# A change to a kernel

A Trainium2 kernel in Tile. Each change is traced through the code before it is run; then its result is given, and at the end why.

## The inputs

From the reference program:

~~~python
D_MODEL = 1024
BATCH = 1
SEQ = 512
DEPTH = 1
D_FF = 2816
A_WIDTH = 512
A_GROUPS = 8
A_GROUP_DIM = A_WIDTH // A_GROUPS
CHUNK = 128
B_HEADS = 8
B_QK_DIM = 64
B_V_DIM = 2 * B_QK_DIM
B_WIDTH = B_HEADS * B_V_DIM
ROPE_THETA = 500000.0
ROT_DIM = B_QK_DIM // 4
Q_BLOCK = 128
NORM_EPS = 1e-6
LN_EPS = 1e-5
COL_SIZES = (D_MODEL, D_MODEL, 2 * A_WIDTH,
             B_HEADS * 2 * B_QK_DIM, B_HEADS * 2 * B_QK_DIM, B_WIDTH)
IN_COLS = sum(COL_SIZES)
COL_SPLITS = tuple(int(c) for c in np.cumsum(COL_SIZES)[:-1])
_first_inputs = first_inputs
_narrow_inputs = first_inputs
D_SSM = 512
SSM_GROUP = 16
N_SSM_GROUPS = D_SSM // SSM_GROUP
SSM_STATE = 64
D_ATTN = D_MODEL - D_SSM
HEAD_DIM = 64
N_Q_HEADS = D_ATTN // HEAD_DIM
N_KV_HEADS = 2
Q_PER_KV = N_Q_HEADS // N_KV_HEADS
KV_DIM = N_KV_HEADS * HEAD_DIM
D_IN = D_SSM + D_ATTN + 2 * KV_DIM
WINDOW = 128
BLOCK = 128
N_BUCKETS = 32
MAX_DISTANCE = 128
CONV_WIDTH = 3
N_MOD = 6
EPS = 1e-6
NEG_INF = -1e30
def setup_inputs(seed=0):
    out = dict(first_inputs(seed))
    for name, value in second_inputs(seed + 1).items():
        if name != "x":
            out[name + "_2"] = value
    return out
def setup_inputs(seed=0):
    import zlib
    import numpy as np
    out = dict(_drawn_inputs(seed))
    spreads = {}
    factors = {'a_ln_gain': 4.415,
     'a_ln_bias': 4.485,
     'b_lambda_q1': 53.12,
     'norm1_w_2': 4.799,
     'lam_re_2': 64.0,
     'lam_im_2': 38.496,
     'log_dt_2': 45.56,
     'ssm_b_re_2': 48.976,
     'ssm_b_im_2': 52.64,
     'ssm_c_re_2': 53.52,
     'ssm_c_im_2': 51.296,
     'b_glu_2': 8.0,
     'q_norm_w_2': 8.0,
     'k_norm_w_2': 8.0,
     'sinks_2': 189.535,
     'out_norm_ssm_2': 6.604,
     'out_norm_attn_2': 6.439,
     'norm2_w_2': 4.353,
     'conv_b_2': 8.0}
    for name, (base, spread) in spreads.items():
        noise = np.random.default_rng([zlib.crc32(name.encode()), seed]).standard_normal(out[name].shape)
        drawn = base * np.exp(spread * noise) if base else spread * noise
        out[name] = jnp.asarray(drawn.astype(out[name].dtype))
    for name, factor in factors.items():
        out[name] = (out[name] * factor).astype(out[name].dtype)
    return out
~~~

## The kernel

This version passes the check below. Parts that the changes do not touch are left out, as marked.

~~~python
import math
from collections import deque
from contextlib import ExitStack
import numpy as np
import concourse.bass as bass
import concourse.tile as tile
from concourse import mybir
from concourse._compat import with_exitstack
from concourse.masks import make_identity
F32 = mybir.dt.float32
F32R = mybir.dt.float32r
I32 = mybir.dt.int32
# ... lines 13 to 17 left out
P = 128
S = 512
D = 1024
DFF = 2816
NFF = DFF // P
# ... lines 23 to 43 left out
def hybrid_blocks_kernel(ctx: ExitStack, tc: tile.TileContext, A: dict, out: bass.AP):
    nc = tc.nc
    A = {k: (v[0] if v.shape[0] == 1 and len(v.shape) > 1 else v) for k, v in A.items()}
# ... lines 47 to 50 left out
    rp = ctx.enter_context(tc.tile_pool(name="raw", bufs=3))
    wp = ctx.enter_context(tc.tile_pool(name="split", bufs=3))
# ... lines 53 to 55 left out
    V, SC, G, T = nc.vector, nc.scalar, nc.gpsimd, nc.tensor
    count = [0]
    def nm(s):
        count[0] += 1
        return f"{s}_{count[0]}"
    def slot(d=F32):
        n = nm("a")
        return apool.tile([P, 512], d, tag="a", name=n)
# ... lines 64 to 69 left out
    def const(shape, name, d=F32):
        return cp.tile(shape, d, tag=name, name=name)
    def dram(shape, name):
# ... lines 73 to 78 stand in the diff
            s.left, s.tiles = [], {}
# ... lines 80 to 92 stand in the diff
        def pump(s, most=3):
            while s.nraw < len(s.raws):
                src, (a, b), own = s.raws[s.nraw]
                if own is not None:
                    if s.first[s.nraw] > s.nsplit + own:
# ... lines 98 to 100 left out
                    s.tiles[s.nraw] = t
# ... lines 102 to 105 left out
                n = nm("raw")
                t = rp.tile([P, 2048], F32, tag="raw", name=n)
                v = t[:, : a * b].rearrange("p (a b) -> p a b", b=b)
                if isinstance(src, list):
                    n = a // len(src)
                    for i, part in enumerate(src):
                        nc.sync.dma_start(v[:, i] if n == 1 else v[:, n * i : n * i + n], part)
                else:
                    nc.sync.dma_start(v, src)
# ... lines 115 to 121 stand in the diff
            if any(r not in s.tiles for r in rids):
                s.finish()
            assert all(r in s.tiles for r in rids), (rid, s.nraw, s.live)
            raw = tuple(s.tiles[r] for r in rids) if several else s.tiles[rid]
            if fn is not None:
                fn(raw)
                s.ready[s.nsplit] = None
            else:
                v = view(raw)
                a, b = (4, 256) if isinstance(v, list) else (len(v), 512) if several else v.shape[1:]
                n = nm("w")
                hi = wp.tile([P, 1024], F32R, tag="hi", name=n + "h")
                lo = wp.tile([P, 1024], F32R, tag="lo", name=n + "l")
                hi = hi[:, : a * b].rearrange("p (a b) -> p a b", b=b)
                lo = lo[:, : a * b].rearrange("p (a b) -> p a b", b=b)
                if isinstance(v, list):
                    parts = [(q, *(t[:, :, P * g : P * g + P].rearrange("p k (j h) -> p k j h", j=8) for t in (hi, lo)))
                             for g, q in enumerate(v)]
                elif several:
                    parts = [(q, hi[:, i], lo[:, i]) for i, q in enumerate(v)]
# ... lines 142 to 146 left out
                def rest():
# ... lines 148 to 157 left out
        def used(s, rid):
            for r in rid if isinstance(rid, tuple) else (rid,):
                s.left[r] -= 1
                if s.left[r] == 0:
                    s.live -= s.raws[r][2] is None
                    del s.tiles[r]
            s.pump()
        def finish(s):
            while s.rest:
                s.rest.popleft()()
        def ahead(s, n=2):
            s.finish()
            while s.nsplit < len(s.units):
                have = sum(1 for i in range(s.ntaken, s.nsplit) if s.units[i][2] is None)
                if have >= n:
                    break
                s.split()
        def take(s, keep=2):
            while s.units[s.ntaken][2] is not None:
                if s.ntaken >= s.nsplit:
                    s.split()
                s.ntaken += 1
            if s.ntaken >= s.nsplit:
                s.split()
            s.finish()
# ... lines 183 to 190 stand in the diff
        return w[r0 : r0 + nk * P, c0 : c0 + nc_].rearrange("(k p) c -> p k c", p=P)
    def add_cols(w, c0, ncols, also=None, fillers=None):
        for c in range(c0, c0 + ncols, 256):
            r = ws.raw(kview(w, 0, 8, c, 256), (8, 256))
            for j in range(2):
                ws.unit(r, lambda t, j=j: t[:, :, j * P : (j + 1) * P],
                        also=also and not j and (lambda t, i=(c - c0) // 256: also(t, i)))
            if fillers:
                add_mod(fillers.popleft())
    def add_slab(w, c0, ncols=512, r0=0, nk=8, kpu=2, also=None):
        kpr = 2048 // ncols
        for k in range(0, nk, kpr):
            n = min(kpr, nk - k)
            r = ws.raw(kview(w, r0 + k * P, n, c0, ncols), (n, ncols))
            for j in range(0, n, kpu):
                ws.unit(r, lambda t, j=j: t[:, j : j + kpu, :], also=also and (lambda t, k=k, j=j: also(t[:, j : j + kpu], k + j)))
# ... lines 207 to 221 left out
    def add_pairs(wa, a0, wb, b0, fillers=(), start=False, also=None):
        fillers = deque(fillers)
        for p in range(NFF // 2):
            if start and p == 0:
                for j in range(2):
                    for w, c in ((wa, a0), (wb, b0)):
                        ws.unit(ws.raw(kview(w, 0, 8, c + j * P, P), (8, P)), lambda t: t)
                continue
            ra = ws.raw(kview(wa, 0, 8, a0 + p * 256, 256), (8, 256))
            rb = ws.raw(kview(wb, 0, 8, b0 + p * 256, 256), (8, 256))
            for j in range(2):
                for i, r in enumerate((ra, rb)):
                    ws.unit(r, lambda t, j=j: t[:, :, j * P : (j + 1) * P],
                            also=(lambda t, i=i: also(t, i)) if also and p == 0 and j == 1 else None)
            for _ in range(2):
                if fillers:
                    add_mod(fillers.popleft())
        return fillers
    def add_mod(it):
        cg, k = it
        r = ws.raw(A["w_mod_2"][k * P : (k + 1) * P, cg * 2048 : (cg + 1) * 2048].rearrange("p (a b) -> p a b", b=512), (4, 512))
        ws.unit(r, fn=lambda t, cg=cg, k=k: mod_step(t, cg, k))
    def add_down(w, fillers=()):
        fillers = deque(fillers)
        for r_ in range(2):
            for k in range(0, NFF, 4):
                n = min(4, NFF - k)
                r = ws.raw(kview(w, k * P, n, r_ * 512, 512), (n, 512))
                for j in range(0, n, 2):
                    ws.unit(r, lambda t, j=j: t[:, j : j + 2, :])
                if fillers:
# ... lines 253 to 258 stand in the diff
        def blk(r, c, j0, n):
            return v[r][:, j0 : j0 + n, c * 512 : c * 512 + 512]
        chunks = [(0, 4), (4, 4), (8, 3)]
        units = [(0, j, min(2, JP - j)) for j in range(0, JP, 2)]
        main = []
        for q in ORDER:
            add = {"q1": (0, 1), "q5": (1, 1), "q6": (1, 0)}.get(q)
# ... lines 266 to 281 stand in the diff
                        side_ids[j] = ids
                also = None
                if q == "q3":
                    also = lambda ts, js=js: [nc.gpsimd.dma_start(t, blk(0, 1, i, 1)[:, 0], accum_op=ALU.add) for t, i in zip(ts, js)]
                ws.unit(side_ids[j] if q == "q7" else ids, lambda ts: ts, also=also)
    side_ids = {}
    def pair_order(i):
        return ("q1", "q5", "q6", "q3", "q7", "q2", "q4") if i else ("q1", "q2", "q5", "q6", "q7", "q3", "q4")
    HALF = (NFF - 2) // 2
    GROUPS = HALF // 2
    class Sums:
        def __init__(s, name, w, c0):
            n = HALF * P
            s.blk = {(r, c): w[512 * r : 512 * r + 512, c0 + 2 * P + c * n : c0 + 2 * P + c * n + n] for r in range(2) for c in range(2)}
            s.t = {k: dram([512, n], f"{name}_t{k}") for k in range(1, 5)}
        def of(s, q):
            return {"q1": s.blk[0, 0], "q2": s.blk[1, 0], "q3": s.blk[1, 1], "q4": s.t[4], "q5": s.t[1], "q6": s.t[2], "q7": s.t[3]}[q]
        def phases(s):
            b, t = s.blk, s.t
            for adds, pairs in ((False, ((1, b[0, 0]), (3, b[1, 1]))), (True, ((1, b[0, 1]), (3, b[0, 1]))), (False, ((2, t[1]),)),
                                (True, ((2, b[1, 1]),)), (False, ((4, t[2]),)), (True, ((4, b[1, 0]),))):
                ops = []
                for to, src in pairs:
                    for r in range(0, 512, P):
                        if adds:
                            ops.append(lambda o=t[to][r : r + P], i=src[r : r + P]: nc.gpsimd.dma_start(o, i, accum_op=ALU.add))
                        else:
                            ops.append(lambda o=t[to][r : r + P], i=src[r : r + P]: nc.sync.dma_start(o, i))
                yield ops
    def sums_beside(*sums):
# ... lines 312 to 330 stand in the diff
    w_in = A["w_in"]
    add_cols(w_in, 2048, 512)
    for c0 in (2560, 3072, 3584, 4096, 4608, 5120, 5632):
        add_slab(w_in, c0)
        add_mod(mods.popleft())
    add_mod(mods.popleft())
# ... lines 337 to 339 left out
    add_cols(A["b_w_proj"], 0, 1024, fillers=mods)
    add_cols(A["w_out"], 0, 1024, fillers=mods)
    add_fast_pairs(gate2, A["ffn2_w_gate"], 0, up2, A["ffn2_w_up"], 0, mods)
    assert not mods
    add_down(A["ffn2_w_down"])
    add_slab(A["w_in_2"], 1024, 256, kpu=4, also=lambda v, k: shift_rows("kv", v, k, 0))
    for i in range(2):
        add_slab(A["w_in_2"], 512 + 256 * i, 256, kpu=4, also=lambda v, k, i=i: shift_rows(("q", i), v, k, 0))
    add_cols(A["w_in_2"], 0, 512, also=lambda v, i: shift_rows(("u", i), v, 0, 0))
    last = add_half(A["w_out_2"], 512, most=3)
# ... lines 350 to 356 stand in the diff
        ws.finish()
        for _ in range(n):
            while sides:
# ... lines 360 to 362 left out
                except StopIteration:
                    sides.popleft()
    def drain():
        while sides:
            tick()
# ... lines 368 to 384 left out
    def load_cols(specs, name, eng=nc.gpsimd):
        rows = slot()
        at, n = {}, 0
        for key, src, r, halves in specs:
# ... lines 389 to 417 left out
    first = load_cols([("ffn1_norm", rows_of("ffn1_norm"), 8, False)], "colsN", nc.sync)
# ... lines 419 to 426 left out
        for _ in range(n):
# ... lines 428 to 433 left out
    st = {}
    def mm(p, a, b, first, last):
        T.matmul(p, a, b, start=first, stop=last)
# ... lines 437 to 444 left out
    waiting = deque()
    def later(fn):
        waiting.append(fn)
        while len(waiting) > 1:
            waiting.popleft()()
    def flush():
        while waiting:
            waiting.popleft()()
    def sumsq(m, src, scale=1.0, before=None, eng=None):
# ... lines 454 to 457 left out
        SC.activation(q, src, AF.Square, scale=scale)
        def rest():
# ... lines 460 to 464 left out
    def new_x(m, gain, src, to, scale=1.0, eng=None):
        h, l = slot(F32R), slot(F32R)
        SC.activation(h, src, AF.Copy, scale=gain)
        to[0][m], to[1][m] = h, l
# ... lines 469 to 476 left out
        SC.activation(h, src, AF.Copy, scale=scale)
        V.scalar_tensor_tensor(l, src, scale, f32(h), ALU.mult, ALU.subtract)
        return h, l
    def steps(*fns):
        def gen():
            for f in fns:
                f()
                yield
        sides.append(gen())
    def nop():
# ... lines 487 to 510 left out
    def rsqrt_small(dst, src, scale, which=0):
        SC.activation(dst, src, AF.Sqrt, bias=eps_t[:, which : which + 1], scale=scale)
        V.reciprocal(dst, dst)
    def interleaved(pa, pb, wa, wb, hook, after=False):
# ... lines 515 to 526 left out
    def woven_pair(hook):
        wa, wb = ws.take(1), ws.take(1)
# ... lines 529 to 531 left out
    def pair_layer(n, done, ticks, last, begin=0, mid=None):
        for i in range(begin, n):
            if i == n - 1:
                last()
            if i == 0:
                wa = ws.take(0 if mid else 1)
                wb = ws.take(0 if mid else 1)
                pa, pb = ps(), ps()
                interleaved(pa, pb, wa, wb, mid)
                ws.ahead(2)
                tick(ticks)
            else:
                prs = []
                for _ in range(2):
                    w = ws.take()
                    p = ps()
                    for k in range(8):
                        mmw(p, w[0][:, k], w[1][:, k], xh[k], xl[k], k == 0, k == 7)
                        if k == 3:
                            ws.finish()
                            if ticks > 1:
                                tick()
                    prs.append(p)
                    tick(max(1, ticks - 1))
                pa, pb = prs
            done(i, pa, pb)
    def cols_layer(n, done, src_h, src_l, ticks=1, mid=None):
        for i in range(0, n, 2):
            pair = []
            if i == 0:
                wa = ws.take(1)
                wb = ws.take(1)
# ... lines 564 to 585 left out
    def slab_layer(done, ticks=1):
# ... lines 587 to 601 left out
    def half_layer(n, src_h, src_l, done, ticks=1, mid=None):
# ... lines 603 to 619 left out
    class Down:
        def __init__(s, hid):
            s.hid, s.parts = hid, {}
        def start(s):
            s.ahead(0, 0, 2)
        def ahead(s, rnd, k, n):
            for _ in range(n):
                if k >= NFF:
                    rnd, k = rnd + 1, 0
                if rnd < 2 and (rnd, k) not in s.parts:
                    s.parts[rnd, k] = split_act(s.hid[k])
                k += 1
    def down_layer(down, token_major, done, ticks=1):
        parts = down.parts
        for rnd in range(2):
            pt = [ps() for _ in range(4)]
            for u in range(NFF // 2):
                w = ws.take()
                down.ahead(rnd, 2 * u + 2, 4 if u == NFF // 2 - 1 else 2)
                order = [(kk, t) for kk in range(2) for t in range(4)]
                if u == NFF // 2 - 1:
                    order = [(kk, t) for t in range(4) for kk in range(2)]
                for kk, t in order:
                    k = 2 * u + kk
                    h, l = parts[rnd, k]
                    if token_major:
                        mmx(pt[t], h[:, t * P : (t + 1) * P], l[:, t * P : (t + 1) * P], w[0][:, kk], w[1][:, kk],
                            k == 0, k == NFF - 1)
                    else:
                        mmw(pt[t], w[0][:, kk, t * P : (t + 1) * P], w[1][:, kk, t * P : (t + 1) * P], h, l,
                            k == 0, k == NFF - 1)
                    if u == NFF // 2 - 1 and kk == 1:
                        done(rnd, t, pt[t])
                    if (kk, t) == order[3]:
                        ws.finish()
                del parts[rnd, 2 * u], parts[rnd, 2 * u + 1]
                tick(ticks)
    class FastPairs:
# ... lines 658 to 664 stand in the diff
                        10: [lambda: s.cut("q4")]}
        def source(s, q, k):
            t, at = {"q1": (s.x[k], 0), "q2": (s.x[k + 4], 0), "q4": (s.x[k + 4], 1), "q6": (s.x[k], 0), "q7": (s.x[k], 1),
                     "q5": (s.g[k], 1), "q3": (s.g[k], 0)}[q]
            return t[:, 256 * at : 256 * at + 256]
        def cut(s, q):
            for k in range(4):
                src = s.source(q, k)
                p = s.parts[q, k] = slot(F32R)
                SC.activation(p[:, :256], src, AF.Copy)
                s.half.append((p, src))
        def cut_rest(s):
            while s.half:
                p, src = s.half.popleft()
                V.tensor_tensor(p[:, 256:], src, f32(p[:, :256]), ALU.subtract)
# ... lines 680 to 685 left out
        def s2(s, k):
            e = s.x[k][:, :256]
            V.tensor_tensor(e, s.g[k][:, 256:], e, ALU.subtract)
# ... lines 689 to 691 left out
        def run(s, ticks, last):
            at = 0
            for i in range(GROUPS):
                bank, kept = {}, {}
                for q in pair_order(i):
                    for j in range(2):
# ... lines 698 to 700 left out
                        while s.late and s.late[0][0] <= at:
                            s.late.popleft()[1]()
                        small_work = s.beside.pop(at, [])
                        if q == "q2":
                            b = bank["x", j] = ps()
                        elif q in ("q1", "q5"):
                            b = bank["y" if q == "q1" else "z", j] = ps()
                        else:
                            b = bank["z" if q == "q3" else "y", j]
                        fresh = q in ("q1", "q2", "q5")
                        for f in small_work:
                            f()
                        for k in range(4):
                            for a in range(2):
                                p = s.parts[q, k]
                                h, l = p[:, :256], p[:, 256:]
                                wh, wl = w[0][:, 4 * a + k], w[1][:, 4 * a + k]
                                for n, (v, u) in enumerate(((wh, h), (wh, l), (wl, h))):
                                    T.matmul(b[:, 256 * a : 256 * a + 256], v, u, start=fresh and k == 0 and a == 0 and n == 0,
                                             stop=k == 3 and n == 2, skip_group_check=True)
                            if k == 1:
# ... lines 722 to 727 stand in the diff
            while s.late:
                s.late.popleft()[1]()
        def evict(s, at, i, q, j, b, kept):
            m = 2 + 2 * i + j
            def keep(key):
                def f():
                    o = kept[key, j] = slot()
                    SC.copy(o, b)
# ... lines 736 to 748 stand in the diff
                "q7": [out("q5", m + HALF, 1, ALU.subtract, True)], "q4": [last]}[q])
    def ffn(next_gain, ticks, mid=None, fast=None):
        hid = [None] * NFF if fast else []
# ... lines 752 to 757 left out
        def gate_up(i, pg, pu):
# ... lines 759 to 765 left out
            while held:
                gate_up_1(*held.pop(0))
        def gate_up_1(pg, pu):
# ... lines 769 to 771 left out
            SC.activation(g, g, AF.Silu)
            V.tensor_tensor(u, pu, r, ALU.mult)
            V.tensor_tensor(u, u, g, ALU.mult)
            hid.append(u)
        def first(k):
# ... lines 777 to 782 left out
        def normed(k):
            xn[k] = slot()
            V.scalar_tensor_tensor(xn[k], x[k], C[fast][:, k : k + 1], st["r"], ALU.mult, ALU.mult)
            if k == 3:
                layer.cut("q1")
            if k == 1:
# ... lines 789 to 795 stand in the diff
            SC.activation(o, t[:, :256], AF.Silu)
            def rest():
                V.tensor_tensor(o, t[:, 256:], o, ALU.mult)
            return rest
        down = Down(hid)
        if fast:
            xn = [None] * 8
            layer = FastPairs(xn, halves)
            pairs = [woven_pair(first), woven_pair(normed)]
            tick()
            def scaled(t):
                V.tensor_tensor(t[0], t[0], r, ALU.mult)
                SC.activation(t[0], t[0], AF.Silu)
                V.tensor_tensor(t[1], t[1], r, ALU.mult)
            r = st["r"]
            steps(*[nop] * 16)
            for i in range(2):
                t = [slot(), slot()]
                for o, p in zip(t, pairs[i]):
# ... lines 815 to 825 stand in the diff
        def done(rnd, t, p):
            m = 4 * rnd + t
            if m == 4:
                warm_sqrt()
            n = slot()
            V.scalar_tensor_tensor(n, p, 0.5, x[m], ALU.mult, ALU.add)
            x[m] = n
            new_x(m, C[next_gain][:, m : m + 1], n, (xh, xl))
            if m == 7:
                flush()
        down_layer(down, False, done)
# ... lines 837 to 842 left out
    def sin_cos(sin, cos, a):
        SC.activation(sin, a, AF.Sin)
        SC.activation(cos, a, AF.Abs)
        SC.activation(cos, cos, AF.Sin, scale=-1.0, bias=halfpi)
    E = {}
# ... lines 848 to 871 left out
        for key, g in (("q", gq), ("k", gk)):
# ... lines 873 to 918 left out
        for half in range(2):
# ... lines 920 to 922 left out
        for half in range(2):
# ... lines 924 to 943 left out
    def prep_cols():
# ... lines 945 to 955 left out
        cb = A["conv_b_2"].rearrange("(k p) -> k p", p=P)
# ... lines 957 to 960 left out
        for _ in range(16):
# ... lines 962 to 973 left out
    def prep_bias():
        rb = slot()
# ... lines 976 to 984 left out
        for b, lo, hi in t5_runs():
# ... lines 986 to 1078 left out
        for half in range(2):
# ... lines 1080 to 1187 left out
    modT = const([P, 48], "modT")
# ... lines 1189 to 1238 left out
    def shift_rows(key, v, k0, c, pool=True):
        if not pool:
            a = part[key] = slot()
            for k in range(8):
                if k:
                    V.scalar_tensor_tensor(a[:, 0:256], v[:, k], modT[:, c + k : c + k + 1], a[:, 0:256], ALU.mult, ALU.add)
                else:
                    V.tensor_scalar(a[:, 0:256], v[:, k], modT[:, c : c + 1], None, ALU.mult)
            return
        for k in range(k0, k0 + v.shape[1], 2):
            b = slot()
            G.tensor_tensor(b.rearrange("p (k c) -> p k c", c=256), v[:, k - k0 : k - k0 + 2],
                            modT[:, c + k : c + k + 2].unsqueeze(2).broadcast_to([P, 2, 256]), ALU.mult)
            if k == 0:
                part[key] = b
            else:
                G.tensor_tensor(part[key], part[key], b, ALU.add)
        if k == 6:
            G.tensor_tensor(part[key][:, 0:256], part[key][:, 0:256], part[key][:, 256:512], ALU.add)
# ... lines 1258 to 1269 left out
        SC.activation(xh[m], p, AF.Copy, scale=gain)
# ... lines 1271 to 1301 left out
    drain()
# ... lines 1303 to 1324 left out
        SC.activation(v, p, AF.Gelu, scale=rc[:, t : t + 1])
# ... lines 1326 to 1356 left out
    def qk_slab(which, half):
# ... lines 1358 to 1360 left out
        def done(t, p):
            z, q = slot(), slot()
            SC.activation(z, p, AF.Copy, scale=rc[:, t : t + 1])
            SC.activation(q, z, AF.Square)
            later(lambda: V.tensor_reduce(ssq[:, t], q.rearrange("p (h d) -> p h d", d=64), AX.X, ALU.add))
            zs.append(z)
# ... lines 1367 to 1376 left out
        def trans():
            dst = qT if which == "q" else kT
            col = E["gv"][:, 0:1] if which == "q" else E["gv"][:, 1:2]
# ... lines 1380 to 1409 left out
    for half in range(2):
        for h in range(4):
            vh[4 * half + h] = slot()
        def done(t, p, half=half):
            for h in range(4):
                o = vh[4 * half + h][:, t * P : (t + 1) * P]
                i = p[:, h * P : (h + 1) * P]
                if h % 2:
                    SC.activation(o, i, AF.Copy, scale=rc[:, t : t + 1])
                else:
                    V.tensor_scalar(o, i, rc[:, t : t + 1], None, ALU.mult)
        slab_layer(done, 2)
    drain()
# ... lines 1423 to 1499 left out
        for _, h in fin:
            finish(h)
            outs.append((0, h))
        for _ in range(4):
# ... lines 1504 to 1511 left out
    def gate(lst):
        def done(i, p):
            g = slot()
            V.tensor_tensor(g, p, r, ALU.mult)
            SC.activation(g, g, AF.Tanh, scale=0.5)
            lst.append(g)
        return done
# ... lines 1519 to 1524 left out
    def done_b(i, p):
# ... lines 1526 to 1528 left out
        SC.activation(h, gb[i], AF.Copy)
# ... lines 1530 to 1533 left out
    cols_layer(8, done_b, ybh, ybl, mid=lambda k: tick() if k < 7 else drain())
# ... lines 1535 to 1540 left out
        new_x(i, C["ffn2_norm"][:, i : i + 1], n, (xh, xl))
        if i == 7:
            flush()
# ... lines 1544 to 1549 stand in the diff
        h = slot()
        V.tensor_tensor(h, x[m], r, ALU.mult)
        a, b, l = slot(F32R), slot(), slot(F32R)
        SC.activation(a, h, AF.Identity, scale=scale[:, m : m + 1], bias=shift[:, m : m + 1])
        if m % 2:
            V.tensor_scalar(b, h, scale[:, m : m + 1], shift[:, m : m + 1], ALU.mult, ALU.add)
        else:
            SC.activation(b, h, AF.Identity, scale=scale[:, m : m + 1], bias=shift[:, m : m + 1])
        later(lambda: V.tensor_tensor(l, b, f32(a), ALU.subtract))
        st["h"][0].append(a)
        st["h"][1].append(l)
    def use_modulated():
        flush()
        xh[:], xl[:] = st["h"]
    u_d = dram([32, 16, 8, 64], "u_d")
    s5 = {}
    def load_s5(key, src, n):
        three = len(src.shape) == 3
        s5[key] = []
# ... lines 1569 to 1575 left out
    def slab256(done, by_k=False, mid=None):
# ... lines 1577 to 1645 left out
    qss, qz, q2 = {}, {}, [None] * 4
    def q_half(half):
        qss[half] = const([P, 4, 4], f"qss{half}")
        qz[half] = [slot(), slot()]
        def done(t, p):
            z = qz[half][t // 2][:, (t % 2) * 256 : (t % 2) * 256 + 256]
            V.scalar_tensor_tensor(z, p[:, 0:256], st["rc"][:, t : t + 1], qs[:, 256 * half : 256 * half + 256], ALU.mult, ALU.add)
            q = slot()
            SC.activation(q[:, 0:256], z, AF.Square)
            later(lambda: V.tensor_reduce(qss[half][:, t], heads_view(q, 4), AX.X, ALU.add))
# ... lines 1656 to 1692 left out
    def sc2(n, i):
        h0 = 4 * (i // 2) + i % 2
        rows = slice(64 * (i % 2), 64 * (i % 2) + 64)
        lo = 0 if n else P
# ... lines 1697 to 1713 left out
    def tr2(n, i):
# ... lines 1715 to 1718 left out
        lo = 0 if n else 1
# ... lines 1720 to 1727 left out
    def pv2(n, i):
# ... lines 1729 to 1732 left out
        lo = 0 if n else 1
# ... lines 1734 to 1773 left out
        for r_, key in ((0, "er"), (1, "ei")):
# ... lines 1775 to 1849 left out
    drain()
# ... lines 1851 to 1853 left out
    drain()
# ... lines 1855 to 1890 left out
    drain()
# ... lines 1892 to 1900 left out
    drain()
# ... lines 1902 to 1905 left out
        SC.activation(t, p, AF.Tanh, scale=0.5, bias=E["hb"][:, i : i + 1])
# ... lines 1907 to 1913 left out
    def done_o3(i, p):
# ... lines 1915 to 1919 left out
        while held:
            i, p = held.pop(0)
            t = slot()
            V.scalar_tensor_tensor(t, p, modT[:, 16 + i : 17 + i], st["rs"], ALU.mult, ALU.mult)
            V.tensor_tensor(t, t, x[i], ALU.add)
            x[i] = t
            new_x(i, E["scale2"][:, i : i + 1], t, (xh, xl), eng=G if i < 6 else V)
# ... lines 1927 to 1935 left out
    def x_tokens(cg, t):
        p = ps()
        for m in range(4):
            T.transpose(p[:, m * P : (m + 1) * P], x[4 * cg + m][:, t * P : (t + 1) * P], ident)
        xt[cg, t] = slot()
# ... lines 1941 to 1962 stand in the diff
        if k == 5:
            ws.finish()
        if k == 6:
            st["r"] = norm_rows(st["rc"])
# ... lines 1967 to 1995 stand in the diff
            V.tensor_tensor(g, e, o, ALU.subtract)
            V.tensor_tensor(e[:, 256:], e[:, :256], e[:, 256:], ALU.subtract)
            V.tensor_tensor(g[:, :256], g[:, 256:], g[:, :256], ALU.subtract)
        def begin(s, n):
            for _ in range(n):
                if not s.todo:
                    return
                q, j = s.todo.popleft()
                t, at = {"q1": (hid[2 * j], 0), "q5": (s.g[j], 1), "q6": (hid[2 * j], 0), "q3": (s.g[j], 0),
                         "q7": (hid[2 * j], 1), "q2": (hid[2 * j + 1], 0), "q4": (hid[2 * j + 1], 1)}[q]
                src = t[:, 256 * at : 256 * at + 256]
                p = slot(F32R)
                SC.activation(p[:, :256], src, AF.Copy)
                s.parts[q, j] = p
                s.half.append((p, src))
        def end(s):
            while s.half:
                p, src = s.half.popleft()
                V.tensor_tensor(p[:, 256:], src, f32(p[:, :256]), ALU.subtract)
        def ahead(s, n):
            s.begin(n)
            s.end()
        def run(s):
            bank = {k: [ps() for _ in range(2)] for k in ("y", "x", "z")}
            kept = {}
            late = deque()
# ... lines 2022 to 2036 left out
            def c12(t):
                o = kept["v"][t]
                V.tensor_tensor(o, bank["z"][t], o, ALU.subtract)
                put(0, t, 1, o)
            def c22(t):
                o = kept["q5"][t]
                V.tensor_tensor(o, o, bank["y"][t], ALU.subtract)
                put(1, t, 1, o)
            def c21(t):
                o = slot()
                V.tensor_tensor(o, bank["y"][t], E["g2"][0], ALU.mult)
                V.tensor_tensor(xt[0, 2 + t], xt[0, 2 + t], o, ALU.add)
            def s2(j):
                e = hid[2 * j][:, :256]
                V.tensor_tensor(e, s.g[j][:, 256:], e, ALU.subtract)
            for q in ORDER:
                b = {"q2": "x", "q4": "x", "q5": "z", "q3": "z"}.get(q, "y")
                if q == "q4":
                    bank["x"] = [ps() for _ in range(2)]
                banks = bank[b]
# ... lines 2057 to 2063 stand in the diff
                            late.popleft()()
                    order = [(i, t) for i in js for t in range(2)]
                    if j + 2 >= JP or (q == "q4" and j + 4 >= JP):
# ... lines 2067 to 2085 stand in the diff
                             "q2": [lambda: c11(0), lambda: c11(1)],
                             "q5": [lambda: keep("q5", "z")],
                             "q6": [lambda: keep("v", "y")],
                             "q3": [lambda: c12(0), lambda: c12(1)],
                             "q7": [lambda: c22(0), lambda: c22(1), lambda: c21(0), lambda: c21(1)],
                             "q4": []}[q])
            for t in range(2):
                o = slot()
                V.tensor_tensor(o, bank["x"][t], E["g2"][0], ALU.mult)
# ... lines 2095 to 2102 stand in the diff
        'b_lambda_q2', 'b_lambda_k2', 'b_subln', 'b_w_proj', 'w_out', 'ffn2_norm', 'ffn2_w_gate', 'ffn2_w_up',
        'ffn2_w_down', 'c_2', 'w_mod_2', 'b_mod_2', 'norm1_w_2', 'w_in_2', 'lam_re_2', 'lam_im_2', 'log_dt_2',
        'ssm_b_re_2', 'ssm_b_im_2', 'ssm_c_re_2', 'ssm_c_im_2', 'ssm_d_2', 'w_glu_2', 'b_glu_2', 'q_norm_w_2',
        'k_norm_w_2', 'rel_bias_2', 'sinks_2', 'out_norm_ssm_2', 'out_norm_attn_2', 'w_out_2', 'norm2_w_2',
        'w_up_2', 'conv_w_2', 'conv_b_2', 'w_down_2']
_OUTS = [((1, 512, 1024), 'float32')]
def kernel(**inputs):
# ... lines 2110 to 2121 left out
    for i, (shape, dtype) in enumerate(_OUTS):
# ... lines 2123 to 2129 left out
~~~

## The check

Each version is built for the chip and then run in the instruction-level simulator with its race detector on. The run must end, and the outputs must be finite and agree with the reference within bounds. A version can fail by a data race, a semaphore race, a deadlock, NaN or inf, wrong values, a read of memory that it has not written, or a refusal by the build. The simulator fills memory that was never written with NaN and refuses most reads of bytes that still belong to an earlier tile. Tile gives a tile its slot at its first write; tiles of one tag take their slots in the order in which the code first writes them, while other ready work may be reordered; a deadlock over slots is found when the kernel is built.

## Change 1, to the kernel above

~~~diff
--- before.py
+++ after.py
@@ -73,6 +73,11 @@
         return dp.tile(shape, F32, tag=name, name=name)
     def f32(t):
         return t.bitcast(F32)
+    class Tiles:
+        def __init__(s, tiles):
+            s.t = tiles
+        def __getitem__(s, at):
+            return s.t[at[1] // 4][:, at[1] % 4 * P : at[1] % 4 * P + P]
     class Stream:
         def __init__(s):
             s.raws, s.units, s.first = [], [], []
@@ -80,13 +85,16 @@
             s.nraw = s.nsplit = s.ntaken = s.live = 0
             s.ready = {}
             s.rest = deque()
-            s.beside, s.pace = deque(), 1
+            s.beside, s.pace, s.many = deque(), 1, 1
+            s.slow, s.begun = set(), {}
         def raw(s, src, shape, own=None):
             s.raws.append((src, shape, own))
             s.left.append(0)
             s.first.append(len(s.units))
             return len(s.raws) - 1
-        def unit(s, rid, view=None, fn=None, also=None):
+        def unit(s, rid, view=None, fn=None, also=None, slow=False):
+            if slow:
+                s.slow.add(len(s.units))
             s.units.append((rid, view, fn, also))
             for r in rid if isinstance(rid, tuple) else (rid,):
                 s.left[r] += 1
@@ -115,7 +123,24 @@
                 s.tiles[s.nraw] = v
                 s.live += 1
                 s.nraw += 1
+        def begin_slow(s, n):
+            rid, view, _, _ = s.units[n]
+            v = view(s.tiles[rid])
+            hi, lo = [slot(F32R) for _ in range(2)], [slot(F32R) for _ in range(2)]
+            for a in range(2):
+                h, l = (t[a].rearrange("p (k c) -> p k c", c=P) for t in (hi, lo))
+                SC.activation(h, v[:, 4 * a : 4 * a + 4], AF.Copy)
+                SC.activation(l, f32(h), AF.Copy, scale=-1.0)
+                nc.gpsimd.dma_start(l, v[:, 4 * a : 4 * a + 4], accum_op=ALU.add)
+            s.begun[n] = (Tiles(hi), Tiles(lo))
+            s.used(rid)
         def split(s):
+            if s.nsplit in s.slow:
+                if s.nsplit not in s.begun:
+                    s.begin_slow(s.nsplit)
+                s.ready[s.nsplit] = s.begun.pop(s.nsplit)
+                s.nsplit += 1
+                return
             rid, view, fn, also = s.units[s.nsplit]
             several = isinstance(rid, tuple)
             rids = rid if several else (rid,)
@@ -183,8 +208,11 @@
             w = s.ready.pop(s.ntaken)
             s.ntaken += 1
             s.ahead(keep)
-            if s.beside and s.ntaken % s.pace == 0:
-                s.beside.popleft()()
+            if s.nsplit in s.slow and s.nsplit not in s.begun and s.units[s.nsplit][0] in s.tiles:
+                s.begin_slow(s.nsplit)
+            if s.pace and s.ntaken % s.pace == 0:
+                for _ in range(min(s.many, len(s.beside))):
+                    s.beside.popleft()()
             return w
     ws = Stream()
     def kview(w, r0, nk, c0, nc_):
@@ -253,6 +281,7 @@
                     add_mod(fillers.popleft())
         assert not fillers
     JP = NFF // 2
+    JO = (0, 6, 1, 7, 2, 8, 3, 9, 4, 10, 5)
     ORDER = ("q1", "q2", "q5", "q6", "q3", "q7", "q4")
     def add_fast_down(w):
         v = w.rearrange("(j h p) c -> h p j c", h=2, p=P)
@@ -266,16 +295,17 @@
             if q in ("q1", "q5", "q6", "q4"):
                 for ci, (j0, n) in enumerate(chunks):
                     if q == "q1":
-                        main.append(ws.raw(blk(0, 0, j0, n), (n, 512)))
+                        main.append(ws.raw([blk(0, 0, i, 1)[:, 0] for i in JO[j0 : j0 + n]], (n, 512)))
                     for j in range(0, n, 2):
                         m = min(2, n - j)
                         ws.unit(main[ci], lambda t, j=j, m=m: t[:, j : j + m, :],
-                                also=(lambda t, a=add, j0=j0, n=n: nc.gpsimd.dma_start(t, blk(*a, j0, n), accum_op=ALU.add))
+                                also=(lambda t, a=add, j0=j0, n=n: [
+                                    nc.gpsimd.dma_start(t[:, i], blk(*a, JO[j0 + i], 1)[:, 0], accum_op=ALU.add) for i in range(n)])
                                 if add and j + m == n else None)
                 continue
             r, c = (1, 0) if q == "q2" else (1, 1)
             for j in range(0, JP, 2):
-                js = range(j, min(j + 2, JP))
+                js = JO[j : j + 2]
                 if q != "q7":
                     ids = tuple(ws.raw(blk(r, c, i, 1)[:, 0], (1, 512), 8 if q == "q2" else 12) for i in js)
                     if q == "q3":
@@ -312,19 +342,20 @@
         for ops in zip(*[x.phases() for x in sums]):
             for o in ops:
                 ws.beside.extend(o)
-    def add_fast_pairs(sa, wa, a0, sb, wb, b0, fillers=None):
+    def add_fast_pairs(sa, wa, a0, sb, wb, b0, fillers=None, also=None, slow=()):
         ra, rb = (ws.raw(kview(w, 0, 8, c, 256), (8, 256)) for w, c in ((wa, a0), (wb, b0)))
         for j in range(2):
-            for r in (ra, rb):
-                ws.unit(r, lambda t, j=j: t[:, :, j * P : (j + 1) * P])
+            for n, r in enumerate((ra, rb)):
+                ws.unit(r, lambda t, j=j: t[:, :, j * P : (j + 1) * P], also=(lambda t, n=n: also(t, n)) if also and j else None)
         for i in range(GROUPS):
             for q in pair_order(i):
                 r = ws.raw([kview(x.of(q), 0, 4, 256 * i, 256) for x in (sa, sb)], (8, 256))
                 for j in range(2):
-                    ws.unit(r, lambda t, j=j: t[:, :, j * P : (j + 1) * P])
+                    ws.unit(r, lambda t, j=j: t[:, :, j * P : (j + 1) * P], slow=j == 1 and q in slow)
                 if fillers and i and q in ("q1", "q5"):
                     add_mod(fillers.popleft())
     gate2, up2 = Sums("gate2", A["ffn2_w_gate"], 0), Sums("up2", A["ffn2_w_up"], 0)
+    val2, act2 = Sums("val2", A["w_up_2"], 0), Sums("act2", A["w_up_2"], DFF)
     mods = deque((cg, k) for cg in range(3) for k in range(8))
     add_pairs(A["ffn1_w_gate"], 0, A["ffn1_w_up"], 0, start=True)
     add_down(A["ffn1_w_down"])
@@ -350,7 +381,7 @@
     add_glu(A["w_glu_2"])
     last()
     add_half(A["w_out_2"], 0, mixed=True)
-    add_pairs(A["w_up_2"], 0, A["w_up_2"], DFF, also=lambda v, i: shift_rows(("up", i), v, 0, 24, i))
+    add_fast_pairs(val2, A["w_up_2"], 0, act2, A["w_up_2"], DFF, also=lambda v, i: shift_rows(("up", i), v, 0, 24, i), slow=("q5", "q3", "q2", "q4"))
     add_fast_down(A["w_down_2"])
     sides = deque()
     def tick(n=1):
@@ -658,7 +689,7 @@
         def __init__(s, xs, done):
             s.x, s.done = xs, done
             s.parts, s.half, s.g = {}, deque(), [None] * 4
-            s.late = deque()
+            s.late, s.queue = deque(), deque()
             each = lambda f: lambda: [f(k) for k in range(4)]
             s.beside = {0: [lambda: s.cut("q2")], 1: [each(s.diff)], 2: [lambda: s.cut("q5")], 3: [each(s.s3)],
                         4: [each(s.s2), lambda: s.cut("q6")], 6: [lambda: s.cut("q7")], 7: [each(s.s4)], 8: [lambda: s.cut("q3")],
@@ -722,6 +753,8 @@
                                 ws.finish()
                                 s.cut_rest()
                         s.evict(at, i, q, j, b, kept)
+                        if s.queue:
+                            s.queue.popleft()()
                         for _ in range(ticks):
                             tick()
                         at += 1
@@ -736,13 +769,14 @@
                 return f
             def out(key, m, half, op, rev=False):
                 def f():
-                    o = kept[key, j]
-                    V.tensor_tensor(o, *((o, b) if rev else (b, o)), op)
-                    rest = s.done(m, half, o)
-                    s.late.append((at + 2, rest))
+                    rest = s.done(m, half, b, kept[key, j], op, rev)
+                    if rest:
+                        s.late.append((at + 2, rest))
                 return f
             def last():
-                s.late.append((at + 2, s.done(m, 1, b)))
+                rest = s.done(m, 1, b)
+                if rest:
+                    s.late.append((at + 2, rest))
             s.late.extend((at + 1, f) for f in {
                 "q1": [keep("q1")], "q5": [keep("q5")], "q6": [keep("v")],
                 "q2": [out("q1", m, 0, ALU.add)], "q3": [out("v", m + HALF, 0, ALU.subtract)],
@@ -789,7 +823,10 @@
                 ws.finish()
             if k == 6:
                 layer.cut_rest()
-        def halves(m, half, t):
+        def halves(m, half, t, o=None, op=None, rev=False):
+            if o is not None:
+                V.tensor_tensor(o, *((o, t) if rev else (t, o)), op)
+                t = o
             if hid[m] is None:
                 hid[m] = slot()
             o = hid[m][:, 256 * half : 256 * half + 256]
@@ -815,11 +852,14 @@
                     SC.copy(o, p)
                 hid[i] = t[1]
                 steps(lambda t=t: scaled(t), nop, lambda t=t: V.tensor_tensor(t[1], t[1], t[0], ALU.mult))
+            ws.pace = 0
             layer.run(ticks, down.start)
+            ws.pace = 1
         else:
             def started(i, pg, pu):
                 if i == 7:
                     sums_beside(gate2, up2)
+                    sums_beside(val2, act2)
                 gate_up(i, pg, pu)
             pair_layer(NFF, started, ticks, down.start, mid=mid)
             ws.pace = 2
@@ -1544,6 +1584,7 @@
     cols_layer(8, done_o, mh, ml)
     ffn("scale1", 1, fast="ffn2_norm")
     drain()
+    ws.many = 3
     def modulated(m, r, scale, shift):
         if m == 0:
             st["h"] = ([], [])
@@ -1941,22 +1982,27 @@
         SC.copy(xt[cg, t], p)
     hid = [None] * NFF
     def done_up(i, pval, pgate):
-        if i == NFF - 1 and not down.first:
-            down.first.append(lambda: done_up(i, pval, pgate))
-            return
+        for f in conv(i, pval, pgate):
+            f()
+    def conv(i, pval, pgate):
         col = {w: (C[w][:, i : i + 1], C[w][:, i + NFF : i + NFF + 1]) for w in ("w0", "w1", "w2", "cb")}
-        v, g = slot(), slot()
-        SC.activation(g, pgate, AF.Identity, scale=col["w2"][1], bias=col["cb"][1])
-        SC.activation(v, pval, AF.Identity, scale=col["w2"][0], bias=col["cb"][0])
-        V.scalar_tensor_tensor(g[:, 1:], pgate[:, :511], col["w1"][1], g[:, 1:], ALU.mult, ALU.add)
-        V.scalar_tensor_tensor(g[:, 2:], pgate[:, :510], col["w0"][1], g[:, 2:], ALU.mult, ALU.add)
-        SC.activation(g, g, AF.Silu)
-        V.scalar_tensor_tensor(v[:, 1:], pval[:, :511], col["w1"][0], v[:, 1:], ALU.mult, ALU.add)
-        V.scalar_tensor_tensor(v[:, 2:], pval[:, :510], col["w0"][0], v[:, 2:], ALU.mult, ALU.add)
-        V.tensor_tensor(v, v, g, ALU.mult)
-        hid[i] = v
-        if i % 2:
-            down.sums(i // 2)
+        t = {}
+        def gate():
+            g = t["g"] = slot()
+            SC.activation(g, pgate, AF.Identity, scale=col["w2"][1], bias=col["cb"][1])
+            V.scalar_tensor_tensor(g[:, 1:], pgate[:, :511], col["w1"][1], g[:, 1:], ALU.mult, ALU.add)
+            V.scalar_tensor_tensor(g[:, 2:], pgate[:, :510], col["w0"][1], g[:, 2:], ALU.mult, ALU.add)
+            SC.activation(g, g, AF.Silu)
+        def value():
+            v, g = slot(), t["g"]
+            SC.activation(v, pval, AF.Identity, scale=col["w2"][0], bias=col["cb"][0])
+            V.scalar_tensor_tensor(v[:, 1:], pval[:, :511], col["w1"][0], v[:, 1:], ALU.mult, ALU.add)
+            V.scalar_tensor_tensor(v[:, 2:], pval[:, :510], col["w0"][0], v[:, 2:], ALU.mult, ALU.add)
+            V.tensor_tensor(v, v, g, ALU.mult)
+            hid[i] = v
+            if hid[i ^ 1] is not None:
+                down.sums(i // 2)
+        return gate, value
     def beside_first(k):
         if k == 4:
             st["rc"] = norm_begin(soon=True)
@@ -1967,29 +2013,53 @@
     def beside_second(k):
         if k == 1:
             ws.ahead(1)
-        modulated(k, st["r"], E["scale2"], modT[:, 24:32])
+        h, xn[k] = slot(), slot()
+        V.tensor_tensor(h, x[k], st["r"], ALU.mult)
+        SC.activation(xn[k], h, AF.Identity, scale=E["scale2"][:, k : k + 1], bias=modT[:, 24 + k : 25 + k])
+        if k == 4:
+            layer.cut("q1")
         if k == 6:
+            layer.cut_rest()
             pc = ps()
             for i in range(4):
                 mm(pc[:, i : i + 1], part["up", i % 2][:, i // 2 * P : i // 2 * P + P], ones[:, 0:1], True, True)
             st["shifts"] = const([P, 4], "shifts2")
             V.tensor_copy(st["shifts"], pc[:, 0:4])
+    vg = {}
+    def quadrant(m, half, p, o=None, op=None, rev=False):
+        if m not in vg:
+            vg[m] = (slot(), slot())
+        for a, d in enumerate(vg[m]):
+            d, q = d[:, 256 * half : 256 * half + 256], p[:, 256 * a : 256 * a + 256]
+            if o is None:
+                SC.copy(d, q)
+            else:
+                r = o[:, 256 * a : 256 * a + 256]
+                V.tensor_tensor(d, *((r, q) if rev else (q, r)), op)
+        if half:
+            layer.queue.extend(conv(m, *vg.pop(m)))
+    xn = [None] * 8
+    layer = FastPairs(xn, quadrant)
+    while ws.beside:
+        ws.beside.popleft()()
     pairs = [woven_pair(beside_first), woven_pair(beside_second)]
-    use_modulated()
-    def scaled(i):
+    for i in range(2):
         for j, p in enumerate(pairs[i]):
             t = slot()
-            V.tensor_tensor(t, p, st["r"], ALU.mult)
+            SC.copy(t, p)
+            pairs[i][j] = t
+    def scaled(i):
+        for j, t in enumerate(pairs[i]):
+            V.tensor_tensor(t, t, st["r"], ALU.mult)
             SC.activation(t, t, AF.Identity, bias=st["shifts"][:, 2 * i + j : 2 * i + j + 1])
-            pairs[i][j] = t
-    steps(lambda: scaled(0), lambda: scaled(1), nop, lambda: done_up(0, *pairs[0]), nop, lambda: done_up(1, *pairs[1]), nop, *[lambda cg=cg, t=t: x_tokens(cg, t) for cg in range(2) for t in range(4)],
+    steps(*[nop] * 14, lambda: scaled(0), nop, lambda: scaled(1), nop, lambda: done_up(0, *pairs[0]), nop, lambda: done_up(1, *pairs[1]), nop, *[lambda cg=cg, t=t: x_tokens(cg, t) for cg in range(2) for t in range(4)],
           *[lambda i=i: mod_rows(i) for i in range(2)])
     class FastDown:
         def __init__(s):
             s.g = {}
             s.parts = {}
             s.half, s.first = deque(), deque()
-            s.todo = deque((q, j) for q in ORDER for j in range(JP))
+            s.todo = deque((q, j) for q in ORDER for j in JO)
         def sums(s, j):
             e, o = hid[2 * j], hid[2 * j + 1]
             g = s.g[j] = slot()
@@ -2057,7 +2127,7 @@
                 fresh = q in ("q1", "q5", "q2", "q4")
                 for j in range(0, JP, 2):
                     w = ws.take()
-                    js = range(j, min(j + 2, JP))
+                    js = JO[j : j + 2]
                     s.begin(2)
                     for _ in range(2 if q == "q4" else 1):
                         if j >= 2 and late:
@@ -2067,19 +2137,18 @@
                         order = [(i, t) for t in range(2) for i in js]
                     for n, (i, t) in enumerate(order):
                         h, l = (s.parts[q, i][:, 256 * a + t * P : 256 * a + (t + 1) * P] for a in range(2))
-                        wh, wl = w[0][:, i - j], w[1][:, i - j]
+                        wh, wl = w[0][:, js.index(i)], w[1][:, js.index(i)]
                         for a, b, k in ((h, wh, 0), (h, wl, 1), (l, wh, 2)):
-                            T.matmul(banks[t], a, b, start=fresh and i == 0 and k == 0, stop=i == JP - 1 and k == 2,
+                            T.matmul(banks[t], a, b, start=fresh and i == JO[0] and k == 0, stop=i == JO[-1] and k == 2,
                                      skip_group_check=True)
                         if n == min(1, len(order) - 1):
                             ws.finish()
                             s.end()
-                            if s.first:
-                                s.first[0]()
-                                s.first.popleft()
+                            for _ in range(min(2, len(s.first))):
+                                s.first.popleft()()
                             if q in ("q2", "q5") and j < 6:
-                                for i2 in range(j, j + 2):
-                                    s2(i2 if q == "q2" else 6 + i2) if q == "q2" or 6 + i2 < JP else None
+                                for i2 in JO[j : j + 2] if q == "q2" else JO[6 + j : 8 + j]:
+                                    s2(i2)
                     for i in js:
                         del s.parts[q, i]
                 late.extend({"q1": [lambda: keep("q1", "y")],
@@ -2095,8 +2164,9 @@
                 V.tensor_tensor(o, o, xt[0, 2 + t], ALU.add)
                 nc.sync.dma_start(out[(2 + t) * P : (3 + t) * P, :512], o)
     down = FastDown()
-    pair_layer(NFF, done_up, 1, lambda: down.ahead(4), 2)
-    drain()
+    layer.run(1, drain)
+    down.ahead(4)
+    down.first.extend(layer.queue)
     down.run()
 _INS = ['x', 'positions', 'ffn1_norm', 'ffn1_w_gate', 'ffn1_w_up', 'ffn1_w_down', 'mix_norm', 'w_in', 'a_ln_gain',
         'a_ln_bias', 'a_w_s', 'a_b_s', 'a_w_proj', 'b_q_norm', 'b_k_norm', 'b_lambda_q1', 'b_lambda_k1',
~~~

### Trace

1. The diff, in order.
   - `Tiles` maps `[:, k]` to one of two slots.
   - Stream gains `many`, `slow`, `begun` and `begin_slow`. The latter uses four F32R slots per slow unit, with a GpSimd accumulating DMA into `l`. `take` now pops up to `many` beside ops.
   - `JO` reorders the down-projection row blocks in raws, units, matmuls and `s2`.
   - `add_fast_pairs` gains `also` and `slow`. `val2`/`act2` are new `Sums` over `w_up_2`.
   - `FastPairs` gains `queue`, popped once per step. `out` hands the bank and the kept tile to `done`, `last` the bank alone.
   - `halves` does the combination itself. `ws.pace` goes to 0 and then to 1, and `ws.many = 3`.
   - `done_up` becomes `conv`, returning `gate` and `value`. `quadrant` and `vg` feed it.
   - `FastDown` uses `JO` and pops two of `first` per step. `layer.run(1, drain)` replaces the pair layer.

2. `Tiles` and `begin_slow`. `s.t[at[1] // 4][:, at[1] % 4 * P : ...]` with k = 0..7 gives slots 0 and 1, each 4 × 128 = 512 columns, which fits `[P, 512]`. The run loop reads `w[0][:, 4 * a + k]`, so `at = (slice, int)` and the index works. Values: `h` is rounded v, `l` is -h, then `+= v` by DMA, so l = v - h. The Trainium skill's DMA page allows accumulate and cast on the GpSimd path only, and this DMA is issued there. Tile orders the DMA after the ScalarE write of `l`. `s.used(rid)` comes after those reads are issued, and the raw slot's release depends on them. Whether the slot pool holds four more tiles per slow unit cannot be formed, because the pool's size is left out.

3. Does the stream order survive the early `begin_slow`? `take` begins only unit `nsplit`, stores it in `begun`, and `split` pops it and increments `nsplit`. There is no double begin.

4. `JO`. JO = (0,6,1,7,2,8,3,9,4,10,5), a permutation of 0..10. Chunks (0,4), (4,4), (8,3) give list sources of 4, 4 and 3 parts; in `pump`, n = a // len(src) = 1, so `v[:, i]` receives one block. The `also` accumulations index `JO[j0 + i]`, the same block. `js = JO[j : j + 2]` is (0,6), then (1,7), and last (5,); units of width 2, ..., 1 match. `js.index(i)` is 0 or 1. `start` at i == 0 is the first trip and `stop` at i == 5 the last, so each bank opens and closes once.

5. Does `s2` overwrite hid halves too early? It runs over JO[0:6] in q2 and JO[6:11] in q5. Begins total 4 + 2 per step, six steps a product: by the third step of q5, 34 are begun, so q6's item 0 (index 33) begins after its `s2` from q2. At q5's last step 40 are begun, reaching item 6, whose `s2` ran at q5's j = 0. Closed by `s.end()` standing before the `s2` calls, as well as those counts.

6. DRAM sums. `sums_beside(val2, act2)` queues after gate2/up2; `while ws.beside: ws.beside.popleft()()` flushes before the woven pairs. `phases` writes only `t[1..4]`, while q1 and q2 are the original `b[0,0]` and `b[1,0]`. The fifth raw of the layer is the first from `t`, and three raw buffers cannot reach it before the flush.

7. `halves` in ffn2: each call writes its own half of `hid[m]`, and combines `o` before the activation. With HALF = 10, m and m + 10 get two halves each. Here arrival order is irrelevant, since nothing consumes `hid[m]` at the second call.

8. `quadrant`, by contrast, acts upon arrival: `if half: layer.queue.extend(conv(m, *vg.pop(m)))`. Does half 0 always come before half 1? The mapping in `evict`:
   - `"q2": [out("q1", m, 0, ...)]` and `"q4": [last]`, with `last` giving half 1 of m.
   - `"q3": [out("v", m + HALF, 0, ...)]` and `"q7": [out("q5", m + HALF, 1, ...)]`.

   For i ≥ 1, `pair_order` is q1, q5, q6, q3, q7, q2, q4: q3 before q7 and q2 before q4. Order holds in groups 1 to 4.

9. For i = 0 the conditional takes the second tuple: `("q1", "q2", "q5", "q6", "q7", "q3", "q4")`. q7 stands before q3. By step number: q1 0–1, q2 2–3, q5 4–5, q6 6–7, q7 8–9, q3 10–11, q4 12–13.
   - q7, j = 0, m = 2: its late entry is (9, f). At step 9, f calls `quadrant(12, 1, b, kept["q5", 0], ...)`.
   - `12 not in vg`, so two slots are made. Only `d[:, 256:512]` of each is written.
   - half is 1: `vg.pop(12)` goes into `conv`, and gate and value enter the queue.
   - The queue was empty: m = 2 and 3 have had only half 0 (from q2), and their half 1 awaits q4. So the same step 9 runs `s.queue.popleft()()`, which is `gate` for 12.
   - `SC.activation(g, pgate, AF.Identity, ...)` reads all 512 columns of `pgate`. Columns 0..255 have no writer.
   - q3, j = 0 at step 10 then calls `quadrant(12, 0, ...)` at step 11. As 12 was popped, it makes two fresh slots; the old pair never gets its half 0.

10. Could something else fill those columns? `pgate` is `vg[12][1]`, a new `slot()` with tag "a". Its only writes are in `quadrant`. Those slots have been recycled through many layers, so the first 1024 bytes still belong to an earlier tile. The same occurs for m = 13 one step later.

11. The remaining places. Leftover queue: after the final late flush, three entries remain (value of m = 10, gate and value of m = 11). `down.first` pops two then one, so `sums(5)` runs in the second step; q1's block 5 is index 10, begun in the fourth. `ahead(4)` needs blocks 0, 6, 1, 7, whose second partners are queued well before. `layer.cut("q1")` at k == 4 reads `xn[0..3]`, already written.

12. Weighing. The read in step 9 is certain on every schedule, since code order alone leaves half the tile unwritten. Slot pressure from the slow units is merely possible. The forecast is a refused read of unwritten or foreign bytes at the first group's `gate` for m = 12.

Verdict before the run: it reads memory that it has not written, or goes out of bounds (chance of passing: 4 in 100).

### Result

The version read memory that it had not written, or went out of bounds.

~~~text
RuntimeError: Attempt to read data for sbuf tensor a_2164_13789 (id: 1981) accessed memory that's potentially conflicting with
  - a_2102_13395 (line 63, id: 1919)
~~~

## Trying a fix

Step 9 of the trace found this fault: `a_2164_13789` is likely the `vg[12]` tile that `gate` reads as `pgate`, and `a_2102_13395` the slot's earlier tile. A repair must queue `conv` on a tile pair's second arrival, whichever half that is; `pair_order` can then stay.

~~~diff
--- before.py
+++ after.py
@@ -2028,5 +2028,6 @@
     vg = {}
     def quadrant(m, half, p, o=None, op=None, rev=False):
-        if m not in vg:
+        second = m in vg
+        if not second:
             vg[m] = (slot(), slot())
         for a, d in enumerate(vg[m]):
@@ -2037,5 +2038,5 @@
                 r = o[:, 256 * a : 256 * a + 256]
                 V.tensor_tensor(d, *((r, q) if rev else (q, r)), op)
-        if half:
+        if second:
             layer.queue.extend(conv(m, *vg.pop(m)))
     xn = [None] * 8
~~~

Blocks 12 and 13 now enter the queue at steps 11 and 12, after both halves are written; the other blocks keep their moment. The queue peaks at five entries at step 14, is empty after step 18, and still ends with three leftovers. The new risk is slots: the pairs of blocks 2, 3, 12 and 13 are held together, eight tiles beside the slow units' fours, in a pool whose size is left out. Chance of passing: 77 in 100.

The patched version passed the check.

The pass confirms that starting `conv` on a pair's second arrival gives valid output, and that the slots suffice with the pairs of 2, 3, 12 and 13 held together. It does not identify which tile the message meant, and the patched version was not run on a chip. The patch cures the fault: the convolutions of 12 and 13 now follow both writes of their tiles, and `slow` and `pair_order` stay whole. Behind them in the queue, the convolutions of 2 and 3 run two steps later than before. The word "must" above is too strong: a first group with `q3` before `q7`, its cuts moved to match, would also make half 1 the last write.

## Why change 1 failed

A consumer that reads a whole tile may start only after the last of its partial writes, whichever write that is. The rule comes from `conv`, whose `gate` reads all 512 columns, while each `quadrant` call writes 256 of them.

The code settles that a chip would be harmed: blocks 12 and 13 would be computed from stale columns, and their half 0 would go into fresh slots that nothing reads.

The older `halves` wrote and read only its own half per call, so order did not matter there.

The trace in hindsight. Step 9 decided it, with step 8 for the later groups and step 10 for the missing writer. One false remark is in step 10: "The same occurs for m = 13 one step later". `quadrant(13, 1, ...)` does arrive at step 10, but that step pops the value part of 12, so the gate of 13 would run at step 11, two steps after 12's. Another, harmless, is in step 4: "each bank opens and closes once". `fresh` is false for q6, q7 and q3, so the "y" banks get one start, in q1, and a stop at the end of each of q1, q6 and q7.

Step 2 left slot pressure open on left-out lines. The patched version passed with the second unit of all four products still slow, so that pressure causes no deadlock there. The pass also shows that the check accepts the accumulating DMA into `l`, the `JO` order and the leftover queue of step 11.

To carry over. When a consumer is triggered by one named half of a tile, list the arrival order of both halves in every branch of the schedule, the first group's separate order included, and check that the trigger is the last write, or let the last arrival be the trigger.
